# Transformer block with convolution, spatial gating, differential and top-k attention, feed-forward layers

A Trainium2 kernel in raw Bass, and a series of changes to it. Each change is traced through the code, then its result is given.

The kernel streams 189 weight chunks from HBM through four slots: the sync queue loads a chunk, the pool engine splits it into a high and a low part, and the tensor engine multiplies with three matmuls per product. All eight PSUM banks take products, and `NB`, the eighth, takes normalisation sums too. The vector and scalar engines empty the banks, run the causal convolution, gating, normalisation, activation and attention steps, and write the high and low operands of the next product. Every queue is written by hand, and counting semaphores order them: `split_ready` and `chunk_done` guard the weight slots, `evacuated` guards the banks, and pairs such as `mixed` and `mix_used` guard single buffers. Constants such as `C_U` and `E_OUT1` turn a place in the program into the count that a wait needs.

## The inputs

The reference program's inputs, by name, type and shape:

~~~text
x: float32 [1, 512, 1024]
norm1_g: float32 [1, 1024]
w_in: float32 [1, 1024, 2048]
sgu_ln_g: float32 [1, 512]
sgu_ln_b: float32 [1, 512]
sgu_w: float32 [1, 4, 128, 128]
sgu_b: float32 [1, 4, 128]
conv_w: float32 [1, 31, 512]
conv_b: float32 [1, 512]
conv_ln_g: float32 [1, 512]
conv_ln_b: float32 [1, 512]
w_out: float32 [1, 1024, 1024]
norm2_g: float32 [1, 1024]
w_ff1: float32 [1, 1024, 4096]
w_ff2: float32 [1, 4096, 1024]
final_g: float32 [1024]
w_in_2: float32 [1, 1024, 3656]
w_out_2: float32 [1, 1024, 1024]
w_up_2: float32 [1, 1024, 4096]
w_down_2: float32 [1, 4096, 1024]
g_pre_mix_2: float32 [1, 1024]
g_post_mix_2: float32 [1, 1024]
g_pre_mlp_2: float32 [1, 1024]
g_post_mlp_2: float32 [1, 1024]
g_diff_sub_2: float32 [1, 128]
lambda_q1_2: float32 [1, 64]
lambda_k1_2: float32 [1, 64]
lambda_q2_2: float32 [1, 64]
lambda_k2_2: float32 [1, 64]
~~~

## The kernel

This version passes the check below. Parts that the changes do not touch are left out, as marked.

~~~python
from contextlib import ExitStack
import math
import numpy as np
import concourse.bass as bass
from concourse import mybir
F32 = mybir.dt.float32
F32R = mybir.dt.float32r
ALU = mybir.AluOpType
ACT = mybir.ActivationFunctionType
P = 128
D = 1024
S = 512
KT = D // P
TB = S // P
FF = 4 * D
FT = FF // P
FH = FT // 2
TAPS = 31
PAD = TAPS - 1
HEADS = 8
HD = 64
TOPK = 128
DIFF_HEADS = 4
EPS = 1e-6
NEG = -1e30
TAKEN = -3e38
LAM_INIT = 0.8 - 0.6 * math.exp(0.0)
IDX_SCALE = (8 ** -0.5) * (64 ** -0.5)
ATT_SCALE = 64 ** -0.5
SLOTS = 4
POOL_TILES = 2
C_GLU = 0
C_V = C_GLU + 8
C_U = C_V + 4
C_OUT1 = C_U + 4
C_FF1 = C_OUT1 + 8
C_IDXK = C_FF1 + 4 * FH
C_QI = C_IDXK + 1
C_QD = C_QI + 4
C_KD = C_QD + 4
C_VD = C_KD + 4
C_VA = C_VD + 4
C_QA = C_VA + 4
C_KA = C_QA + 4
C_OUT2 = C_KA + 4
C_FF2 = C_OUT2 + 8
CHUNKS = C_FF2 + 4 * FH
# ... lines 48 to 50 left out
E_VD = E_P2 + 13
E_VA = E_VD + 4
E_QA = E_VA + 4
E_OUT2 = E_QA + 8
E_FF2 = E_OUT2 + 8
DIFF_TILES = DIFF_HEADS * TB
TILES = DIFF_TILES + HEADS * TB
STEPS_AFTER = (2, 1, 2, 1, 2, 1, 1, 1)
def tile_of(n):
    if n < DIFF_TILES:
        return True, n // TB, n % TB
    return False, (n - DIFF_TILES) // TB, n % TB
def score_tile(n):
    return 2 * n if n < DIFF_TILES else DIFF_TILES + n
COLS = {}
# ... lines 66 to 71 left out
NCOLS = _at
ROW_LNG, ROW_LNB, ROW_BS, ROW_LAM = 0, S, 2 * S, 3 * S
NROWS = 3 * S + 4 * HD
def build(nc, a):
    ctx = ExitStack()
    with ctx:
        place = [nc.sbuf_base + (-nc.sbuf_base) % 64]
        def size(shape):
            return 4 * int(np.prod(shape[1:]))
        def at(name, shape, dt, offset):
            return nc.alloc_sbuf_tensor_at(name, shape, dt, offset=offset)
        def sb(name, shape, dt=F32):
            offset = place[0]
            place[0] += size(shape) + (-size(shape)) % 32
            return at(name, shape, dt, offset)
        def sem(name):
            return ctx.enter_context(nc.semaphore(name))
# ... lines 89 to 155 left out
        bank = [ctx.enter_context(nc.psum_tensor(f"bank{i}", [P, S], F32)) for i in range(8)]
        NB = bank[7]
# ... lines 158 to 167 left out
        evacuated, down_out = sem("evacuated"), sem("down_out")
        dve_chain = sem("dve_chain")
        sig_ready, glu_ready, conv_step = sem("sig_ready"), sem("glu_ready"), sem("conv_step")
        centered, cm_ready, head_sq, silu_ready = (
            sem("centered"), sem("cm_ready"), sem("head_sq"), sem("silu_ready"))
        u_ready, v_stats, v_std, v_factor, v_normed, v_gained, v_done = (
            sem("u_ready"), sem("v_stats"), sem("v_std"), sem("v_factor"), sem("v_normed"),
            sem("v_gained"), sem("v_done"))
        mixed, mix_used = sem("mixed"), sem("mix_used")
        mixa_high, mixa_low, mixb_high, mixb_low = (
            sem("mixa_high"), sem("mixa_low"), sem("mixb_high"), sem("mixb_low"))
        square_ready, uh_ready, ul_ready = sem("square_ready"), sem("uh_ready"), sem("ul_ready")
        natural_done = sem("natural_done")
        gain_ready, second_mean, lam_dots, x3_ready = (
            sem("gain_ready"), sem("second_mean"), sem("lam_dots"), sem("x3_ready"))
        tables_scaled, rope_step, rope_ready = sem("tables_scaled"), sem("rope_step"), sem("rope_ready")
        rope_moved = [sem("rope_moved_even"), sem("rope_moved_odd")]
        ki_ready, ki_moved, wi_transposed, wnat_ready = (
            sem("ki_ready"), sem("ki_moved"), sem("wi_transposed"), sem("wnat_ready"))
        logit_done, relu_out, score_step, top_step = (
            sem("logit_done"), sem("relu_out"), sem("score_step"), sem("top_step"))
        scores_done, shifted, exp_done, probs_ready, turned, pT_ready, pv_done, o_kept = (
            sem("scores_done"), sem("shifted"), sem("exp_done"), sem("probs_ready"), sem("turned"),
            sem("pT_ready"), sem("pv_done"), sem("o_kept"))
        lam_exp, nlam_ready = sem("lam_exp"), sem("nlam_ready")
        y_scaled, y_gained, x4_step = sem("y_scaled"), sem("y_gained"), sem("x4_step")
        result_step, pool_result, stored = sem("result_step"), sem("pool_result"), sem("stored")
        def col(name, k, n=1):
            return cols[:, COLS[name] + k:COLS[name] + k + n]
        block = ctx.enter_context(nc.Block())
        @block.sync
        def _(sp):
            stream = a["wstream"]
            for k in range(KT):
                for c in {0: (0,), 1: (1,), 7: (2,)}.get(k, ()):
                    sp.dma_start(raw[c][:], stream[c]).then_inc(raw_loaded[c], 16)
                sp.dma_start(x[:, k], a["xT"][k]).then_inc(x_loaded[k], 16)
            sp.dma_start(raw[3][:], stream[3]).then_inc(raw_loaded[3], 16)
            with sp.Fori(1, CHUNKS // SLOTS) as i:
                for c in range(SLOTS):
                    sp.wait_ge(split_ready, i * SLOTS + (c - SLOTS + 1))
                    sp.dma_start(raw[c][:], stream[bass.ds(i * SLOTS + c, 1), :, :].rearrange("a p n -> (a p) n")
                                 ).then_inc(raw_loaded[c], 16)
            for n in range(CHUNKS // SLOTS * SLOTS, CHUNKS):
                sp.wait_ge(split_ready, n - SLOTS + 1)
                sp.dma_start(raw[n % SLOTS][:], stream[n]).then_inc(raw_loaded[n % SLOTS], 16)
            vector_tiles = KT - POOL_TILES
            for k in range(vector_tiles):
# ... lines 216 to 223 left out
        def _(pool):
            nc.gpsimd.memset(ident[:], 0.0).then_inc(consts_ready, 1)
            nc.gpsimd.memset(mask[:], 0.0).then_inc(consts_ready, 1)
            nc.gpsimd.memset(center[:], -1.0 / P).then_inc(consts_ready, 1)
            pool.wait_ge(consts_ready, 3)
            nc.gpsimd.affine_select(out=ident[:], in_=ident[:], compare_op=ALU.not_equal, fill=1.0, base=0,
                                    pattern=[[-1, P]], channel_multiplier=1).then_inc(consts_ready, 1)
# ... lines 231 to 238 left out
            nc.gpsimd.memset(gpad[:, :, 0:PAD], 0.0).then_inc(consts_ready, 1)
            def high(c):
                nc.gpsimd.tensor_scalar(wh[c][:], raw[c][:], 1.0, 1.0, ALU.mult, ALU.mult).then_inc(high_ready, 1)
            def low(c):
                nc.gpsimd.tensor_tensor(wl[c][:], raw[c][:], wh[c][:].bitcast(F32), ALU.subtract
                                        ).then_inc(split_ready, 1)
            for c in range(SLOTS):
                pool.wait_ge(raw_loaded[c], 16)
                high(c)
                pool.wait_ge(high_ready, c + 1)
                low(c)
            pool.wait_ge(sguw_loaded, 16)
            nc.gpsimd.affine_select(out=sguw[:], in_=sguw[:], compare_op=ALU.is_ge, fill=0.0, base=0,
                                    pattern=[[0, 4], [1, P]], channel_multiplier=-1).then_inc(sguw_masked, 1)
            def split_rounds(first, last):
                with pool.Fori(first, last) as i:
                    for c in range(SLOTS):
                        pool.wait_ge(raw_loaded[c], i * 16 + 16)
                        pool.wait_ge(chunk_done, i * SLOTS + (c - SLOTS + 1))
                        pool.sem_inc(slot_open, 1)
                        high(c)
                        pool.wait_ge(high_ready, i * SLOTS + (c + 1))
                        low(c)
            def split_chunk(n):
                pool.wait_ge(raw_loaded[n % SLOTS], 16 * (n // SLOTS + 1))
                pool.wait_ge(chunk_done, n - SLOTS + 1)
                high(n % SLOTS)
                pool.wait_ge(high_ready, n + 1)
                low(n % SLOTS)
            def glu(j):
                pool.wait_ge(sig_ready, j + 1)
                pool.wait_ge(glu_ready, j)
                nc.gpsimd.tensor_tensor(gpad[:, j, PAD:], gpad[:, j, PAD:], tmb[j][:], ALU.mult).then_inc(glu_ready, 1)
            def head_low(h):
                pool.wait_ge(mixb_high, h + 1)
                nc.gpsimd.tensor_tensor(ul[:, 4 + h], tmb[2 + h % 2][:], uh[:, 4 + h].bitcast(F32), ALU.subtract
                                        ).then_inc(mixb_low, 1)
            def v_shift():
                for t in range(TB):
                    pool.wait_ge(v_gained, t + 1)
                    nc.gpsimd.tensor_tensor(vg[:, t], vg[:, t], rows[:, ROW_LNB:ROW_LNB + S], ALU.add
                                            ).then_inc(v_done, 1)
            after_chunk = {C_GLU + 7: lambda: glu(1), C_V + 1: lambda: glu(2), C_U: lambda: glu(3),
                           C_U + 2: lambda: head_low(0), C_OUT1 + 1: v_shift, C_OUT1 + 3: lambda: head_low(1),
                           C_OUT1 + 7: lambda: head_low(2)}
            for n in range(SLOTS, C_FF1):
                split_chunk(n)
                if n in after_chunk:
                    after_chunk[n]()
            split_rounds(C_FF1 // SLOTS, C_FF2 // SLOTS + 1)
            pool.wait_ge(bc_used, 13)
            pool.wait_ge(evacuated, E_FF2)
            pool.wait_ge(y_scaled, 1)
            for k in range(1, KT):
                nc.gpsimd.tensor_tensor(y[:, k], y[:, k], rb[:], ALU.mult).then_inc(y_scaled, 1)
            split_rounds(C_FF2 // SLOTS + 1, CHUNKS // SLOTS)
            for n in range(CHUNKS // SLOTS * SLOTS, CHUNKS):
                split_chunk(n)
            pool.wait_ge(bc_used, 15)
            for j in range(POOL_TILES):
                k = KT - POOL_TILES + j
                nc.gpsimd.tensor_tensor(y[:, k], y[:, k], rb[:], ALU.mult).then_inc(pool_result, 1)
                pool.wait_ge(pool_result, 2 * j + 1)
                nc.gpsimd.tensor_tensor(x[:, k], x[:, k], y[:, k], ALU.add).then_inc(pool_result, 1)
        @block.tensor
        def _(pe):
            mm = nc.tensor.matmul
            def three(out, wh_, wl_, mh, ml, start, stop):
                mm(out, wh_, mh, start=start, stop=False)
                mm(out, wh_, ml, start=False, stop=False)
                return mm(out, wl_, mh, start=False, stop=stop)
            def chunk_transposed(s, out, mh, ml, operand=None, tiles0=0, start=True, stop=True, halfway=None):
                for k in range(8):
# ... lines 312 to 316 left out
                    if k == 3 and halfway is not None:
                        halfway()
                last.then_inc(chunk_done, 1)
            def group_natural(n0, b0, before, between=()):
                for j in range(4):
                    s = (n0 + j) % SLOTS
                    pe.wait_ge(split_ready, n0 + j + 1)
                    for t in range(TB):
# ... lines 325 to 334 left out
                        if j == 3 and t < 3:
                            last.then_inc(natural_done, 1)
                    last.then_inc(chunk_done, 1)
                    for stage in between[j:j + 1]:
                        stage()
            def several(n0, banks, operand, norm_at, norm, evacuated_before=None):
                for k in range(8):
# ... lines 342 to 345 left out
                    for c, b in enumerate(banks):
# ... lines 347 to 352 left out
                        if k == 7:
                            last.then_inc(chunk_done, 1)
            def norm_sums(i, src, which, ready, count, src2=None):
                if i >= 1:
                    pe.wait_ge(bc_used, i)
                pe.wait_ge(ready, count)
                for t in range(TB):
                    last = mm(NB[:, t:t + 1], src[:, t * P:t * P + P], inv[:, which:which + 1], start=True, stop=True)
                if src2 is not None:
                    for t in range(TB):
                        last = mm(NB[:, 4 + t:5 + t], src2[:, t * P:t * P + P], inv[:, which:which + 1],
                                  start=True, stop=True)
                last.then_inc(sums_done, 1)
            def norm_spread(i):
                pe.wait_ge(diag_ready, i + 1)
                mm(NB[:], ones[:], diag[:].rearrange("p a b -> p (a b)"), start=True, stop=True).then_inc(bc_done, 1)
            def conv_center(h):
                if h:
                    pe.wait_ge(cm_ready, h)
                pe.wait_ge(conv_step, (h + 1) * TAPS)
                mm(bank[4][:], center[:], conv_a[:, h % 2], start=True, stop=False)
                mm(bank[4][:], center[:], conv_o[:, h % 2], start=False, stop=True).then_inc(centered, 1)
            def mix_tokens(h):
                if h == 0:
                    pe.wait_ge(sguw_masked, 1)
                    pe.wait_ge(v_done, TB)
                if h >= 2:
                    pe.wait_ge(mix_used, h - 1)
                out = bank[5 + h % 2]
                for c in range(TB):
                    mm(out[:, c * P:c * P + P], vg[:, c, h * P:h * P + P], sguw[:, h], start=True, stop=False)
                    last = mm(out[:, c * P:c * P + P], ones[0:1, :], rows[0:1, ROW_BS + h * P:ROW_BS + h * P + P],
                              start=False, stop=True)
                last.then_inc(mixed, 1)
            pe.wait_ge(consts_ready, 11)
            several(C_GLU, (0, 1), (xl_ready, 0), 7, lambda: norm_sums(0, ss, 0, sq_added, KT))
# ... lines 389 to 395 left out
                    conv_center(0)
            group_natural(C_V, 0, E_V - 4, between=(lambda: norm_sums(1, sq[0], 1, head_sq, 1), lambda: norm_spread(1),
                                                    lambda: None, lambda: conv_center(1)))
            for m in range(4):
                n = C_U + m
                pe.wait_ge(split_ready, n + 1)
                pe.wait_ge(evacuated, n - 3)
                chunk_transposed(n % SLOTS, bank[m][:], xh, xl)
                if m == 0:
                    norm_sums(2, sq[1], 1, head_sq, 2)
                if m == 1:
                    norm_spread(2)
            pe.wait_ge(rows_loaded, 16)
            for h in range(4):
                mix_tokens(h)
            def out1(side, m, ks):
                n = C_OUT1 + 4 * side + m
                pe.wait_ge(split_ready, n + 1)
                for o in range(2):
                    out = 2 * m + o
                    b = (0, 1, 2, 3, 5, 6, 2, 3)[out] if side else out % 4
                    if ks[0] == 0 and side and m == 2:
                        pe.wait_ge(mix_used, 4)
                    elif ks[0] == 0:
                        pe.wait_ge(evacuated, E_OUT1 + (out + 5 if side else out - 3))
                    for k in ks:
                        pe.wait_ge((mixa_low, mixb_low)[side], k + 1)
                        ws = slice(k * 256 + o * P, k * 256 + o * P + P)
                        last = three(bank[b][:], wh[n % SLOTS][:, ws], wl[n % SLOTS][:, ws],
                                     uh[:, 4 * side + k], ul[:, 4 * side + k], k == 0, k == 3)
                if ks[-1] == 3:
                    last.then_inc(chunk_done, 1)
            for m in range(4):
                out1(0, m, range(4))
                if m == 0:
                    conv_center(2)
                if m == 1:
                    norm_sums(3, sq[0], 1, head_sq, 3)
                if m == 2:
                    norm_spread(3)
            conv_center(3)
            out1(1, 0, range(3))
            norm_sums(4, sq[1], 1, head_sq, 4)
            out1(1, 1, range(3))
            norm_spread(4)
            out1(1, 2, range(3))
            for m in range(3):
                out1(1, m, range(3, 4))
            out1(1, 3, range(4))
            def feed_forward(c0, e0, down0, xl0, ul0, i, squares, together):
                for h in range(2):
                    up0 = c0 + 2 * FH * h
                    first = 0
                    if h == 0:
                        first = 1
                        if together:
                            several(up0, (0, 1, 2), (xl_ready, xl0), 7, lambda: norm_sums(i, ss, 0, sq_added, squares),
                                    evacuated_before=e0 - 4)
                        for c in range(3 if together else 0, 4):
                            pe.wait_ge(split_ready, up0 + c + 1)
                            pe.wait_ge(evacuated, e0 + c - 3)
                            chunk_transposed((up0 + c) % SLOTS, bank[c][:], xh, xl,
                                             operand=(xl_ready, xl0) if c == 0 else None,
                                             halfway=(lambda: norm_spread(i)) if together else None)
                            if c == 0:
                                norm_sums(i, ss, 0, sq_added, squares)
                            if c == 1:
                                norm_spread(i)
                    with pe.Fori(first, FH // 4) as r:
                        for c in range(4):
                            pe.wait_ge(split_ready, r * 4 + (up0 + c + 1))
                            pe.wait_ge(evacuated, r * 4 + (e0 + h * FH + c - 3))
                            chunk_transposed((up0 + c) % SLOTS, bank[c][:], xh, xl)
                    dn0 = up0 + FH
                    for c in range(4):
                        o, kk = divmod(c, 2)
                        pe.wait_ge(split_ready, dn0 + c + 1)
                        if kk == 0 and down0 + 8 * h:
                            pe.wait_ge(down_out, down0 + 8 * h + o - 1)
                        chunk_transposed((dn0 + c) % SLOTS, bank[4 + o][:], uh, ul, tiles0=8 * kk,
                                         operand=(ul_ready, ul0 + h * FH + 8 * kk) if o == 0 else None,
                                         start=kk == 0, stop=kk == 1)
                    with pe.Fori(1, 4) as r:
                        for c in range(4):
                            o, kk = divmod(c, 2)
                            pe.wait_ge(split_ready, r * 4 + (dn0 + c + 1))
                            if kk == 0:
                                pe.wait_ge(down_out, r * 2 + (down0 + 8 * h + o - 1))
                            chunk_transposed((dn0 + c) % SLOTS, bank[4 + o][:], uh, ul, tiles0=8 * kk,
                                             start=kk == 0, stop=kk == 1)
            feed_forward(C_FF1, E_FF1, 0, KT, 0, 5, 2 * KT, False)
            def project(n, u, operand=None):
                pe.wait_ge(split_ready, n + 1)
                pe.wait_ge(evacuated, E_P2 + u - 3)
                chunk_transposed(n % SLOTS, bank[u % 4][:], xh, xl, operand=operand)
            def logits(i0):
                for i in range(i0, i0 + 4):
                    tb, h = 1 + i // HEADS, i % HEADS
                    N = (tb + 1) * P
# ... lines 495 to 515 left out
            for t in range(TB):
                last = nc.tensor.transpose(bank[6][:, t * 32:t * 32 + 32], tmp[3][64:96, t * P:t * P + P],
                                           ident[64:96, 64:96])
            last.then_inc(wi_transposed, 1)
            project(C_QI + 3, 4)
            project(C_QD, 5)
# ... lines 522 to 527 left out
            def scores(n):
                diff, h, tb = tile_of(n)
                N = (tb + 1) * P
# ... lines 531 to 601 left out
            for m in range(8):
# ... lines 603 to 606 left out
                for k in range(8):
# ... lines 608 to 611 left out
                    last = three(bank[m % 4][:], wh[n % SLOTS][:, ks], wl[n % SLOTS][:, ks], xh[:, kt], xl[:, kt],
                                 k == 0, k == 7)
                last.then_inc(chunk_done, 1)
            norm_sums(12, ss, 0, sq_added, 5 * KT)
            norm_spread(12)
# ... lines 617 to 620 left out
            for t in range(TB):
                ts = slice(t * P, t * P + P)
                mm(NB[:, t:t + 1], ss[:, ts], inv[:, 0:1], start=True, stop=False)
                last = mm(NB[:, t:t + 1], sq[1][:, ts], inv[:, 0:1], start=False, stop=True)
            last.then_inc(sums_done, 1)
            norm_spread(14)
        @block.scalar
        def _(act):
            A = nc.scalar.activation
            act.dma_start(cols[:], a["cols"]).then_inc(cols_loaded, 16)
            def norm_sd(i):
                act.wait_ge(sums_done, i + 1 if i < 7 else i)
                A(sd[:, 0:TB], NB[:, 0:TB], ACT.Sqrt, bias=eps[:]).then_inc(sd_ready, 1)
            def norm_rb(i, out, first=None):
                act.wait_ge(bc_done, i + 1)
                if first is not None:
                    act.wait_ge(*first)
                A(out[:], NB[:], ACT.Copy).then_inc(bc_used, 1)
            squares = [0]
            def square(src, scale=1.0):
                i = squares[0]
                if i >= 2:
                    act.wait_ge(sq_added, i - 1)
                A(sq[i % 2][:], src, ACT.Square, scale=scale).then_inc(sq_ready, 1)
                squares[0] += 1
# ... lines 646 to 651 left out
            act.dma_start(sguw[:], a["sguw"]).then_inc(sguw_loaded, 16)
            act.dma_start(rows[:], a["rows"].partition_broadcast(P)).then_inc(rows_loaded, 16)
            norm_sd(0)
            norm_rb(0, rb)
            def sigmoid(j):
                act.wait_ge(evacuated, 2 * j + 2)
                A(tmb[j][:], tmp[j][:], ACT.Sigmoid).then_inc(sig_ready, 1)
            def head_in(h):
                act.wait_ge(centered, h + 1)
                if h >= 2:
                    act.wait_ge(bc_used, h)
                    act.wait_ge(sums_done, h)
                A(cm[:, h % 2], bank[4][:], ACT.Copy).then_inc(cm_ready, 1)
                act.wait_ge(cm_ready, h + 1)
                if h < 2:
                    act.wait_ge(sq_added, KT)
                A(sq[h % 2][:], cm[:, h % 2], ACT.Square).then_inc(head_sq, 1)
            def head_out(h):
                act.wait_ge(bc_used, h + 2)
                if h >= 2:
                    act.wait_ge(mixb_low, h - 1)
                else:
                    act.wait_ge(glu_ready, h + 3)
                A(tmb[2 + h % 2][:], tmp[2 + h % 2][:], ACT.Silu, scale=col("conv_g", h), bias=col("conv_lb", h)
                  ).then_inc(silu_ready, 1)
                act.wait_ge(silu_ready, h + 1)
                A(uh[:, 4 + h], tmb[2 + h % 2][:], ACT.Copy).then_inc(mixb_high, 1)
            def u_gelu(j):
                act.wait_ge(evacuated, E_U + j + 1)
                A(ug[:, j], tmp[j % 2][:], ACT.Gelu).then_inc(u_ready, 1)
            def v_gelu(t):
                if t < 3:
                    act.wait_ge(natural_done, t + 1)
                else:
                    act.wait_ge(chunk_done, C_V + 4)
                A(vg[:, t], bank[t][:], ACT.Gelu, scale=rn1[:, t:t + 1]).then_inc(evacuated, 1)
            def a_high(h):
                act.wait_ge(mix_used, h + 1)
                A(uh[:, h], tmb[h % 2][:], ACT.Copy).then_inc(mixa_high, 1)
            sigmoid(0)
# ... lines 692 to 698 left out
                v_gelu(t)
            act.wait_ge(v_stats, TB)
            A(mvs[:, :, 2:3], mvs[:, :, 1:2], ACT.Sqrt, bias=eps[:]).then_inc(v_std, 1)
            head_in(1)
            norm_sd(2)
            act.wait_ge(v_factor, 1)
            for t in range(TB):
                A(vg[:, t], vg[:, t], ACT.Identity, scale=mvs[:, t, 3:4], bias=mvs[:, t, 4:5]).then_inc(v_normed, 1)
            u_gelu(0)
            u_gelu(1)
            head_out(1)
            u_gelu(2)
            u_gelu(3)
            for h in range(4):
                a_high(h)
            head_in(2)
            norm_sd(3)
            head_out(2)
            head_in(3)
            norm_sd(4)
            head_out(3)
            for k in range(KT):
                act.wait_ge(evacuated, E_OUT1 + 8 + k + 1)
                A(xh[:, k], x[:, k], ACT.Copy, scale=col("norm2", k)).then_inc(xh_ready, 1)
                if k == 0:
                    act.wait_ge(sums_done, 5)
                square(x[:, k])
# ... lines 726 to 753 left out
            def move_rope(g, dst, m):
                act.wait_ge(rope_ready, g + 1)
                for hh in range(4):
                    for part in range(2):
                        p0 = 64 * (hh % 2) + 32 * part
                        act.dma_start(dst[p0:p0 + 32, 2 * m + hh // 2], ropey[32 * hh:32 * hh + 32, g % 2, part]
                                      ).then_inc(rope_moved[g % 2], 16)
# ... lines 761 to 768 left out
            def relu(i0):
                for i in range(i0, i0 + 4):
                    N = (2 + i // HEADS) * P
                    act.wait_ge(logit_done, i + 1)
                    if i >= 4:
                        act.wait_ge(score_step, i - 3)
                    else:
                        act.wait_ge(sq_added, 4 * KT)
                    A(relus[i % 4][:, 0:N], bank[4 + i % 4][:, 0:N], ACT.Relu).then_inc(relu_out, 1)
            def natural(dst, n0, before):
                for t in range(TB):
                    if t < 3:
                        act.wait_ge(natural_done, before + t + 1)
                    else:
                        act.wait_ge(chunk_done, n0 + 4)
                    A(dst[:, t], bank[(1 + t) % 4][:], ACT.Copy, scale=rn1[:, t:t + 1]).then_inc(evacuated, 1)
            relu(0)
# ... lines 786 to 796 left out
            def exp(n):
                diff, h, tb = tile_of(n)
                N = (tb + 1) * P
                for e in range(2 if diff else 1):
                    slot = 2 * (n % 3) + e
                    act.wait_ge(shifted, score_tile(n) + e + 1)
                    A(probs[slot][:, 0:N], probs[slot][:, 0:N], ACT.Exp, scale=-1.0, bias=soft[:, slot:slot + 1],
                      accum_out=soft[:, 8 + slot:9 + slot]).then_inc(exp_done, 1)
            def keep_turned(n):
                diff, h, tb = tile_of(n)
                N = (tb + 1) * P
# ... lines 808 to 882 left out
        def _(dve):
            V = nc.vector
            chain = [0]
            def link(ins):
                chain[0] += 1
                ins.then_inc(dve_chain, 1)
                dve.wait_ge(dve_chain, chain[0])
            def mul(out, p, q):
                return V.tensor_tensor(out, p, q, ALU.mult)
            squares = [0]
            lows = [0]
            def add_square(acc, first):
# ... lines 895 to 898 left out
                else:
                    dve.wait_ge(sq_added, i)
                    V.tensor_tensor(acc[:], acc[:], sq[i % 2][:], ALU.add).then_inc(sq_added, 1)
                squares[0] += 1
            def low_part(k, src, gain):
                dve.wait_ge(xh_ready, lows[0] + 1)
                V.scalar_tensor_tensor(out=xl[:, k], in0=src, scalar=gain, in1=xh[:, k].bitcast(F32),
                                       op0=ALU.mult, op1=ALU.subtract).then_inc(xl_ready, 1)
                lows[0] += 1
            def low_of(k, src):
                dve.wait_ge(xh_ready, lows[0] + 1)
                V.tensor_tensor(xl[:, k], src, xh[:, k].bitcast(F32), ALU.subtract).then_inc(xl_ready, 1)
                lows[0] += 1
            def spread(i, r):
                if i:
                    dve.wait_ge(bc_done, i)
                V.tensor_tensor(diag[:], ident[:].unsqueeze(1).to_broadcast([P, TB, P]),
                                r.unsqueeze(2).to_broadcast([P, TB, P]), ALU.mult).then_inc(diag_ready, 1)
            def norm_diag(i, keep=None):
                dve.wait_ge(sd_ready, i + 1)
                if i:
                    dve.wait_ge(diag_ready, i)
                link(V.reciprocal(rn[:, 0:TB], sd[:, 0:TB]))
                if keep is not None:
                    link(V.tensor_copy(keep[:], rn[:, 0:TB]))
                spread(i, rn[:, 0:TB])
# ... lines 925 to 931 left out
            def value(j):
                dve.wait_ge(chunk_done, C_GLU + 2 * j + 1)
                mul(gpad[:, j, PAD:], bank[(2 * j) % 4][:], rb[:]).then_inc(evacuated, 1)
            def gate(j):
                dve.wait_ge(chunk_done, C_GLU + 2 * j + 2)
                mul(tmp[j][:], bank[(2 * j + 1) % 4][:], rb[:]).then_inc(evacuated, 1)
            def glu(j):
                dve.wait_ge(sig_ready, j + 1)
                mul(gpad[:, j, PAD:], gpad[:, j, PAD:], tmb[j][:]).then_inc(glu_ready, 1)
            steps = [0]
            def conv(taps):
                for i in range(steps[0], steps[0] + taps):
                    j, t = divmod(i, TAPS)
                    if t == 0:
                        dve.wait_ge(glu_ready, j + 1)
                        if j >= 2:
                            dve.wait_ge(centered, j - 1)
                    acc = (conv_o if t % 2 else conv_a)[:, j % 2]
                    src = gpad[:, j, t:t + S]
                    w = col("conv_w", j * TAPS + t)
                    if t == 0:
                        ins = V.tensor_scalar(acc, src, w, col("conv_b", j), ALU.mult, ALU.add)
                    elif t == 1:
                        ins = V.tensor_scalar(acc, src, w, None, ALU.mult)
                    else:
                        dve.wait_ge(conv_step, i - 1)
                        ins = V.scalar_tensor_tensor(out=acc, in0=src, scalar=w, in1=acc, op0=ALU.mult, op1=ALU.add)
                    ins.then_inc(conv_step, 1)
                steps[0] += taps
            def u_scale(j):
                dve.wait_ge(chunk_done, C_U + j + 1)
                dve.wait_ge(evacuated, E_U)
                if j >= 2:
                    dve.wait_ge(u_ready, j - 1)
                else:
                    dve.wait_ge(sig_ready, 4)
                mul(tmp[j % 2][:], bank[j % 4][:], rb[:]).then_inc(evacuated, 1)
            def head_scale(h):
                dve.wait_ge(bc_done, h + 2)
                if h >= 2:
                    dve.wait_ge(silu_ready, h - 1)
                mul(tmp[2 + h % 2][:], cm[:, h % 2], NB[:]).then_inc(bc_used, 1)
            def head_low(h):
                dve.wait_ge(mixb_high, h + 1)
                dve.wait_ge(mixb_low, h)
                V.tensor_tensor(ul[:, 4 + h], tmb[2 + h % 2][:], uh[:, 4 + h].bitcast(F32), ALU.subtract
                                ).then_inc(mixb_low, 1)
            def v_moments(t):
                dve.wait_ge(evacuated, E_V + t + 1)
                link(V.bn_stats(stats[:, t, 0:6], vg[:, t]))
                V.bn_aggr(mvs[:, t, 0:2], stats[:, t, 0:6]).then_inc(v_stats, 1)
            def v_factors():
                dve.wait_ge(v_std, 1)
                link(V.reciprocal(mvs[:, :, 3:4], mvs[:, :, 2:3]))
                link(mul(mvs[:, :, 5:6], mvs[:, :, 0:1], mvs[:, :, 3:4]))
                V.tensor_scalar(mvs[:, :, 4:5], mvs[:, :, 5:6], -1.0, None, ALU.mult).then_inc(v_factor, 1)
            def v_gain(t):
                dve.wait_ge(v_normed, t + 1)
                mul(vg[:, t], vg[:, t], rows[:, ROW_LNG:ROW_LNG + S]).then_inc(v_gained, 1)
            def gated(h):
                dve.wait_ge(mixed, h + 1)
                dve.wait_ge(u_ready, h + 1)
                if h >= 2:
                    dve.wait_ge(mixa_low, h - 1)
                mul(tmb[h % 2][:], bank[5 + h % 2][:], ug[:, h]).then_inc(mix_used, 1)
            def gated_low(h):
                dve.wait_ge(mixa_high, h + 1)
                V.tensor_tensor(ul[:, h], tmb[h % 2][:], uh[:, h].bitcast(F32), ALU.subtract).then_inc(mixa_low, 1)
            def out1(k, side):
                dve.wait_ge(chunk_done, C_OUT1 + 4 * side + k // 2 + 1)
                if side:
                    dve.wait_ge(evacuated, E_OUT1 + KT)
                b = (0, 1, 2, 3, 5, 6, 2, 3)[k] if side else k % 4
                V.tensor_tensor(x[:, k], bank[b][:], x[:, k], ALU.add).then_inc(evacuated, 1)
            value(0)
            gate(0)
            glu(0)
            conv(5)
            value(1)
            conv(8)
            gate(1)
            conv(2)
            conv(6)
            value(2)
            conv(8)
            gate(2)
            conv(2)
            conv(6)
            value(3)
            conv(8)
            gate(3)
            conv(2)
            conv(3)
            norm_diag(1)
            conv(4)
            head_scale(0)
            conv(2)
            conv(14)
            dve.wait_ge(rows_loaded, 16)
            for t in range(TB):
                v_moments(t)
            conv(2)
            v_factors()
            conv(3)
            norm_diag(2)
            for t in range(TB):
                v_gain(t)
            u_scale(0)
            conv(4)
            u_scale(1)
            head_scale(1)
            conv(8)
            u_scale(2)
            conv(7)
            u_scale(3)
            conv(2)
            gated(0)
            gated(1)
            gated_low(0)
            gated(2)
            gated_low(1)
            gated(3)
            conv(1)
            gated_low(2)
            gated_low(3)
            rest = 4 * TAPS - steps[0]
            conv(rest - 16)
            out1(0, 0)
            out1(1, 0)
            norm_diag(3)
            conv(4)
            out1(2, 0)
            out1(3, 0)
            head_scale(2)
            conv(8)
            out1(4, 0)
            out1(5, 0)
            conv(4)
            out1(6, 0)
            out1(7, 0)
            norm_diag(4)
            head_scale(3)
            head_low(3)
            for k in range(0, KT, 2):
                for j in (k, k + 1):
                    out1(j, 1)
                for j in (k, k + 1):
                    low_part(j, x[:, j], col("norm2", j))
                    add_square(ss, j == 0)
            norm_diag(5)
            dve.wait_ge(bc_used, 6)
            def hidden(h, e0, u0, up0):
                with dve.Fori(0, FH // 4) as r:
                    for c in range(4):
                        dve.wait_ge(chunk_done, r * 4 + (up0 + c + 1))
                        if u0 or h:
                            dve.wait_ge(uh_ready, r * 4 + (u0 + h * FH + c - 3))
# ... lines 1089 to 1091 left out
                        V.tensor_tensor(ul[:, bass.ds(r * 4 + c, 1), :].rearrange("p a n -> p (a n)"), tmb[c][:],
                                        uh[:, bass.ds(r * 4 + c, 1), :].rearrange("p a n -> p (a n)").bitcast(F32),
                                        ALU.subtract).then_inc(ul_ready, 1)
            def down_loop(dn0, acc, add, done0):
                with dve.Fori(0, 4) as r:
                    for o in range(2):
                        dve.wait_ge(chunk_done, r * 4 + (dn0 + 2 * o + 2))
                        dst = acc[:, bass.ds(r * 2 + o, 1), :].rearrange("p a n -> p (a n)")
                        if add:
                            V.tensor_tensor(dst, bank[4 + o][:], dst, ALU.add).then_inc(down_out, 1)
                        else:
                            V.tensor_copy(dst, bank[4 + o][:]).then_inc(down_out, 1)
            def down_tile(k, dn0, acc, done0):
                dve.wait_ge(chunk_done, dn0 + 2 * k + 2)
                dve.wait_ge(down_out, done0)
                V.tensor_tensor(acc[:, k], bank[4 + k % 2][:], acc[:, k], ALU.add).then_inc(down_out, 1)
            hidden(0, E_FF1, 0, C_FF1)
            down_loop(C_FF1 + FH, x, True, 0)
            hidden(1, E_FF1, 0, C_FF1 + 2 * FH)
            link(V.tensor_scalar(diff_gain[:], col("diff_g", 0), 1.0 - LAM_INIT, None, ALU.mult))
            mul(fgp[:], col("final", 0, 8), col("pre_mix", 0, 8)).then_inc(gain_ready, 1)
            dve.wait_ge(gain_ready, 1)
            for k in range(KT):
# ... lines 1115 to 1130 left out
            link(mul(stats[:, 0, 0:4], rn[:, 0:4], NB[:, 4:8]))
            mul(rn[:, 4:8], stats[:, 0, 0:4], rn[:, 0:4]).then_inc(second_mean, 1)
            dve.wait_ge(sd_ready, 8)
            link(V.reciprocal(stats[:, 1, 0:4], sd[:, 4:8]))
# ... lines 1135 to 1138 left out
            dve.wait_ge(tables_loaded, 32)
            mul(cosr[:], cosr[:], rb[:]).then_inc(tables_scaled, 1)
            mul(sinr[:], sinr[:], rb[:]).then_inc(tables_scaled, 1)
            dve.wait_ge(tables_scaled, 2)
            dve.wait_ge(lam_dots, 2)
            dve.wait_ge(chunk_done, C_IDXK + 1)
            b0 = bank[0]
            link(mul(tmp[0][0:32, :], b0[0:32, :], cosr[0:32, :]))
# ... lines 1147 to 1153 left out
            def rope_first(g, n, first):
                dve.wait_ge(chunk_done, n + 1)
                if g:
                    dve.wait_ge(rope_ready, g)
                else:
                    dve.wait_ge(ki_ready, 1)
                mul(tmp[0][:], first[:], cosr[:]).then_inc(rope_step, 1)
                mul(tmb[3][:], first[:], sinr[:]).then_inc(evacuated, 1)
            def rope_second(g, n, second):
                dve.wait_ge(chunk_done, n + 2)
                mul(tmp[1][:], second[:], sinr[:]).then_inc(rope_step, 1)
                mul(tmp[2][:], second[:], cosr[:]).then_inc(evacuated, 1)
# ... lines 1166 to 1173 left out
            def early_rope(g):
                rope_first(g, C_QI + 2 * g, bank[(2 * g + 1) % 4])
                rope_second(g, C_QI + 2 * g, bank[(2 * g + 2) % 4])
                rope_join(g, E_P2 + 1 + 2 * g)
            def index_scores(i0):
                for i in range(i0, i0 + 4):
                    tb, h = 1 + i // HEADS, i % HEADS
                    N = (tb + 1) * P
# ... lines 1182 to 1195 left out
            def top(rounds):
                for _ in range(rounds):
                    for q in range(3):
                        N = (q + 2) * P
# ... lines 1200 to 1202 left out
                    for q in range(3):
                        N = (q + 2) * P
# ... lines 1205 to 1230 left out
            def shift(n):
                diff, h, tb = tile_of(n)
                N = (tb + 1) * P
# ... lines 1234 to 1243 left out
            def normalise(n):
                diff, h, tb = tile_of(n)
                N = (tb + 1) * P
# ... lines 1247 to 1284 left out
            for c, steps in enumerate(STEPS_AFTER):
# ... lines 1286 to 1298 left out
                if c == 6:
                    dve.wait_ge(top_step, marks[0])
                    for tb in range(1, TB):
                        N = (tb + 1) * P
# ... lines 1303 to 1343 left out
def kernel(**inputs):
# ... lines 1345 to 1348 left out
    def columns(v):
        return np.reshape(v, (-1, P)).T
    def tiles(w, n):
        k, m = w.shape
        return w.reshape(k // P, P, m // n, n).transpose(2, 1, 0, 3).reshape(m // n, P, -1)
    def natural(w):
        return w.reshape(4, 2, P, 512).transpose(0, 2, 1, 3).reshape(4, P, 1024)
    def halves(w):
        return w.reshape(D, 2, 4, 2, 32).transpose(0, 1, 3, 2, 4).reshape(D, 512)
    def down(w):
        return w.reshape(2, 2, 8, P, 8, P).transpose(0, 4, 1, 3, 2, 5).reshape(2, 16, P, 1024)
    def feed_forward(w_up, w_down):
        up, dn = tiles(w_up, P).reshape(2, FH, P, 1024), down(w_down)
        return [up[0], dn[0], up[1], dn[1]]
# ... lines 1363 to 1381 left out
    arrays = {
# ... lines 1383 to 1387 left out
        "cos": np.tile(np.cos(angle), (4, 1)),
        "sin": np.tile(np.sin(angle), (4, 1)),
# ... lines 1390 to 1393 left out
    a = {n: nc.dram_tensor(n, v.shape, mybir.dt.from_np(v.dtype), kind="ExternalInput").ap()
         for n, v in arrays.items()}
    a["out"] = nc.dram_tensor("out", (KT, P, S), F32, kind="ExternalOutput").ap()
# ... lines 1397 to 1400 left out
~~~

## The check

Each version is built for the chip and then run in the instruction-level simulator with its race detector on. The run must end, and the outputs must be finite and agree with the reference within bounds. A version can fail by a data race (a PSUM bank conflict among them), a semaphore race, a deadlock, NaN or inf, wrong values, a read of memory that it has not written, or a refusal by the build. The simulator fills memory that was never written with NaN and refuses most reads of bytes that still belong to an earlier tile.

## Change 1, to the kernel above

~~~diff
--- before.py
+++ after.py
@@ -405,19 +405,22 @@
                     norm_sums(2, sq[1], 1, head_sq, 2)
                 if m == 1:
                     norm_spread(2)
-            pe.wait_ge(rows_loaded, 16)
-            for h in range(4):
-                mix_tokens(h)
+                if m == 2:
+                    pe.wait_ge(rows_loaded, 16)
+                    mix_tokens(0)
+                    mix_tokens(1)
+            mix_tokens(2)
+            mix_tokens(3)
             def out1(side, m, ks):
                 n = C_OUT1 + 4 * side + m
                 pe.wait_ge(split_ready, n + 1)
                 for o in range(2):
                     out = 2 * m + o
-                    b = (0, 1, 2, 3, 5, 6, 2, 3)[out] if side else out % 4
+                    b = (0, 1, 2, 3, 5, 6, 0, 1)[out] if side else out % 4
                     if ks[0] == 0 and side and m == 2:
                         pe.wait_ge(mix_used, 4)
                     elif ks[0] == 0:
-                        pe.wait_ge(evacuated, E_OUT1 + (out + 5 if side else out - 3))
+                        pe.wait_ge(evacuated, E_OUT1 + (out - 3 if not side else out + 5 if m < 2 else out + 3))
                     for k in ks:
                         pe.wait_ge((mixa_low, mixb_low)[side], k + 1)
                         ws = slice(k * 256 + o * P, k * 256 + o * P + P)
@@ -708,9 +711,11 @@
             u_gelu(1)
             head_out(1)
             u_gelu(2)
+            a_high(0)
+            a_high(1)
             u_gelu(3)
-            for h in range(4):
-                a_high(h)
+            a_high(2)
+            a_high(3)
             head_in(2)
             norm_sd(3)
             head_out(2)
@@ -1001,7 +1006,7 @@
                 dve.wait_ge(chunk_done, C_OUT1 + 4 * side + k // 2 + 1)
                 if side:
                     dve.wait_ge(evacuated, E_OUT1 + KT)
-                b = (0, 1, 2, 3, 5, 6, 2, 3)[k] if side else k % 4
+                b = (0, 1, 2, 3, 5, 6, 0, 1)[k] if side else k % 4
                 V.tensor_tensor(x[:, k], bank[b][:], x[:, k], ALU.add).then_inc(evacuated, 1)
             value(0)
             gate(0)
@@ -1021,18 +1026,16 @@
             conv(8)
             gate(3)
             conv(2)
-            conv(3)
             norm_diag(1)
-            conv(4)
+            conv(7)
             head_scale(0)
             conv(2)
             conv(14)
             dve.wait_ge(rows_loaded, 16)
             for t in range(TB):
                 v_moments(t)
-            conv(2)
+            conv(3)
             v_factors()
-            conv(3)
             norm_diag(2)
             for t in range(TB):
                 v_gain(t)
@@ -1042,24 +1045,24 @@
             head_scale(1)
             conv(8)
             u_scale(2)
-            conv(7)
-            u_scale(3)
-            conv(2)
             gated(0)
             gated(1)
+            conv(3)
             gated_low(0)
+            gated_low(1)
+            u_scale(3)
+            conv(1)
             gated(2)
-            gated_low(1)
             gated(3)
             conv(1)
             gated_low(2)
             gated_low(3)
             rest = 4 * TAPS - steps[0]
-            conv(rest - 16)
+            conv(rest - 20)
             out1(0, 0)
             out1(1, 0)
             norm_diag(3)
-            conv(4)
+            conv(8)
             out1(2, 0)
             out1(3, 0)
             head_scale(2)
~~~

The change runs `mix_tokens` earlier, reorders the gating on three engines, and moves the last two second-side `out1` tiles to banks 0 and 1. Two things are to be checked: whether `v_done` can reach `TB` before chunk `C_U + 3` is multiplied, and whether the `evacuated` count awaited before `feed_forward` writes `bank[0]` and `bank[1]` covers the `out1` reads of those banks.

`v_done` is raised by `v_shift`, which the pool runs after `split_chunk(17)`, the entry `C_OUT1 + 1`. That split waits for `chunk_done` 14, so chunks 12 and 13 (`m` 0 and 1) suffice. The four `v_gain` calls that feed it stand before `u_scale(0)`. `mix_tokens(0)` gets its four counts without chunk 15.

`evacuated` takes 8 increments from `value` and `gate`, 4 from `v_gelu` and 4 from `u_scale`, so `E_OUT1` is 16. First-side `out1` brings it to 24, second-side tile `k` to 25 + `k`, and `E_FF1` is 32. `feed_forward` enters `bank[0]` on `pe.wait_ge(evacuated, e0 + c - 3)`, which is 29 and covers tiles 0 to 4.

The new table makes `out1(6, 1)` a reader of `bank[0]`, and its count is 31. `low_part` for the first six tiles precedes it on the vector queue, so early `xl_ready` counts do not order it either. A tensor write and a vector read of one bank stand unordered, which the Trainium skill's PSUM page calls a collision that the hardware does not arbitrate.

Verdict: it fails with a data race.

Result: the version failed with a data race.

~~~text
PsumBankConflict: PSUM bank conflict (core 0): DVE READ(bank0) and the earlier PE WRITE(bank0) both use PSUM bank 0, partitions 0-31, and nothing orders them: the earlier instruction is PE instruction #656 and engine DVE is only synchronized with PE instructions through #641. Two engines may not access one 2048-byte PSUM bank within the same 32-partition quadrant at the same time, reads included and whether or not their bytes overlap (here partitions 0-127 on PE and 0-127 on DVE): the bank is one single-ported RAM per partition and the hardware does not arbitrate. On trn2 the NEFF runs to completion and NRT reports TRAINIUM_NC_ERROR_TYPE_PSUM_COLLISION (NRT_EXEC_COMPLETED_WITH_ERR, code 1004), a colliding read can return corrupted data and a colliding Activation or DVE write is mostly dropped; measured for every pairing of a PE write, an Activation read or write and a DVE read or write in one block, clean across quadrants and across banks. Order the two with a semaphore wait, or put them on different banks. (neuron-cc's scheduler fences such pairs, in a pass concourse does not run; Tile serializes the accesses to each PSUM bank.)
[cut]
~~~

## Change 2, to the kernel above

~~~diff
--- before.py
+++ after.py
@@ -405,9 +405,12 @@
                     norm_sums(2, sq[1], 1, head_sq, 2)
                 if m == 1:
                     norm_spread(2)
-            pe.wait_ge(rows_loaded, 16)
-            for h in range(4):
-                mix_tokens(h)
+                if m == 2:
+                    pe.wait_ge(rows_loaded, 16)
+                    mix_tokens(0)
+                    mix_tokens(1)
+            mix_tokens(2)
+            mix_tokens(3)
             def out1(side, m, ks):
                 n = C_OUT1 + 4 * side + m
                 pe.wait_ge(split_ready, n + 1)
@@ -708,9 +711,11 @@
             u_gelu(1)
             head_out(1)
             u_gelu(2)
+            a_high(0)
+            a_high(1)
             u_gelu(3)
-            for h in range(4):
-                a_high(h)
+            a_high(2)
+            a_high(3)
             head_in(2)
             norm_sd(3)
             head_out(2)
@@ -1021,18 +1026,16 @@
             conv(8)
             gate(3)
             conv(2)
-            conv(3)
             norm_diag(1)
-            conv(4)
+            conv(7)
             head_scale(0)
             conv(2)
             conv(14)
             dve.wait_ge(rows_loaded, 16)
             for t in range(TB):
                 v_moments(t)
-            conv(2)
+            conv(3)
             v_factors()
-            conv(3)
             norm_diag(2)
             for t in range(TB):
                 v_gain(t)
@@ -1042,24 +1045,24 @@
             head_scale(1)
             conv(8)
             u_scale(2)
-            conv(7)
-            u_scale(3)
-            conv(2)
             gated(0)
             gated(1)
+            conv(3)
             gated_low(0)
+            gated_low(1)
+            u_scale(3)
+            conv(1)
             gated(2)
-            gated_low(1)
             gated(3)
             conv(1)
             gated_low(2)
             gated_low(3)
             rest = 4 * TAPS - steps[0]
-            conv(rest - 16)
+            conv(rest - 20)
             out1(0, 0)
             out1(1, 0)
             norm_diag(3)
-            conv(4)
+            conv(8)
             out1(2, 0)
             out1(3, 0)
             head_scale(2)
~~~

The change runs `mix_tokens(0)` and `mix_tokens(1)` before the last `C_U` chunk and reorders `a_high`, `gated`, `u_scale` and the `conv` batches to match. Two things are to be checked: whether `v_done` can reach `TB` without chunk `C_U + 3` being done, and whether the waits among `gated`, `a_high`, `gated_low` and `u_gelu` form no cycle in the new order.

`v_shift` is the pool's entry for `C_OUT1 + 1`, chunk 17, and `split_chunk(17)` waits for `chunk_done` 14. Chunks 12 and 13 give that. The four `v_gained` counts come from `v_gain`, ahead of `u_scale(0)` on the vector engine. `v_done` reaches 4 with chunk 15 still to be multiplied.

The vector engine now runs `gated(0)`, `gated(1)`, `gated_low(0)`, `gated_low(1)`, `u_scale(3)`, `gated(2)`, `gated(3)`. The first two need `mixed` 2 and `u_ready` 2. The two `gated_low` calls need `mixa_high` 1 and 2, from `a_high(0)` and `a_high(1)`, which the scalar queue holds before `u_gelu(3)`, so neither waits on `u_scale(3)`. Chunk 15 needs no `mix_used`. `mix_tokens(2)` and `mix_tokens(3)` need `mix_used` 1 and 2. `gated(3)` needs `u_ready` 4, after `u_scale(3)`. No wait points backwards.

The `conv` batches give 47 steps before `norm_diag(1)`, then 43, then 14, 8, 8 and 4: 124 in all. `norm_diag(3)` stands after step 104, past the 93 of `conv_center(2)`, and `conv_center(3)` gets its 124.

Verdict: it passes the check.

Result: the version passed the check.

## Change 3, on top of change 2

~~~diff
--- before.py
+++ after.py
@@ -293,7 +293,11 @@
                 nc.gpsimd.tensor_tensor(y[:, k], y[:, k], rb[:], ALU.mult).then_inc(y_scaled, 1)
             split_rounds(C_FF2 // SLOTS + 1, CHUNKS // SLOTS)
             for n in range(CHUNKS // SLOTS * SLOTS, CHUNKS):
-                split_chunk(n)
+                pool.wait_ge(raw_loaded[n % SLOTS], 16 * (n // SLOTS + 1))
+                pool.wait_ge(chunk_done, n - SLOTS + 1)
+                high(n % SLOTS)
+                pool.wait_ge(high_ready, n + 1)
+                low(n % SLOTS)
             pool.wait_ge(bc_used, 15)
             for j in range(POOL_TILES):
                 k = KT - POOL_TILES + j
@@ -415,16 +419,13 @@
                 n = C_OUT1 + 4 * side + m
                 pe.wait_ge(split_ready, n + 1)
                 for o in range(2):
-                    out = 2 * m + o
-                    b = (0, 1, 2, 3, 5, 6, 2, 3)[out] if side else out % 4
-                    if ks[0] == 0 and side and m == 2:
-                        pe.wait_ge(mix_used, 4)
-                    elif ks[0] == 0:
-                        pe.wait_ge(evacuated, E_OUT1 + (out + 5 if side else out - 3))
+                    used = E_OUT1 + 8 * side + 2 * m + o
+                    if ks[0] == 0:
+                        pe.wait_ge(evacuated, used - 3)
                     for k in ks:
                         pe.wait_ge((mixa_low, mixb_low)[side], k + 1)
                         ws = slice(k * 256 + o * P, k * 256 + o * P + P)
-                        last = three(bank[b][:], wh[n % SLOTS][:, ws], wl[n % SLOTS][:, ws],
+                        last = three(bank[used % 4][:], wh[n % SLOTS][:, ws], wl[n % SLOTS][:, ws],
                                      uh[:, 4 * side + k], ul[:, 4 * side + k], k == 0, k == 3)
                 if ks[-1] == 3:
                     last.then_inc(chunk_done, 1)
@@ -441,10 +442,10 @@
             norm_sums(4, sq[1], 1, head_sq, 4)
             out1(1, 1, range(3))
             norm_spread(4)
-            out1(1, 2, range(3))
-            for m in range(3):
+            for m in range(2):
                 out1(1, m, range(3, 4))
-            out1(1, 3, range(4))
+            for m in range(2, 4):
+                out1(1, m, range(4))
             def feed_forward(c0, e0, down0, xl0, ul0, i, squares, together):
                 for h in range(2):
                     up0 = c0 + 2 * FH * h
@@ -673,8 +674,6 @@
                 act.wait_ge(bc_used, h + 2)
                 if h >= 2:
                     act.wait_ge(mixb_low, h - 1)
-                else:
-                    act.wait_ge(glu_ready, h + 3)
                 A(tmb[2 + h % 2][:], tmp[2 + h % 2][:], ACT.Silu, scale=col("conv_g", h), bias=col("conv_lb", h)
                   ).then_inc(silu_ready, 1)
                 act.wait_ge(silu_ready, h + 1)
@@ -978,7 +977,6 @@
                 mul(tmp[2 + h % 2][:], cm[:, h % 2], NB[:]).then_inc(bc_used, 1)
             def head_low(h):
                 dve.wait_ge(mixb_high, h + 1)
-                dve.wait_ge(mixb_low, h)
                 V.tensor_tensor(ul[:, 4 + h], tmb[2 + h % 2][:], uh[:, 4 + h].bitcast(F32), ALU.subtract
                                 ).then_inc(mixb_low, 1)
             def v_moments(t):
@@ -992,7 +990,8 @@
                 V.tensor_scalar(mvs[:, :, 4:5], mvs[:, :, 5:6], -1.0, None, ALU.mult).then_inc(v_factor, 1)
             def v_gain(t):
                 dve.wait_ge(v_normed, t + 1)
-                mul(vg[:, t], vg[:, t], rows[:, ROW_LNG:ROW_LNG + S]).then_inc(v_gained, 1)
+                link(mul(vg[:, t], vg[:, t], rows[:, ROW_LNG:ROW_LNG + S]))
+                V.tensor_tensor(vg[:, t], vg[:, t], rows[:, ROW_LNB:ROW_LNB + S], ALU.add).then_inc(v_done, 1)
             def gated(h):
                 dve.wait_ge(mixed, h + 1)
                 dve.wait_ge(u_ready, h + 1)
@@ -1006,8 +1005,7 @@
                 dve.wait_ge(chunk_done, C_OUT1 + 4 * side + k // 2 + 1)
                 if side:
                     dve.wait_ge(evacuated, E_OUT1 + KT)
-                b = (0, 1, 2, 3, 5, 6, 2, 3)[k] if side else k % 4
-                V.tensor_tensor(x[:, k], bank[b][:], x[:, k], ALU.add).then_inc(evacuated, 1)
+                V.tensor_tensor(x[:, k], bank[k % 4][:], x[:, k], ALU.add).then_inc(evacuated, 1)
             value(0)
             gate(0)
             glu(0)
@@ -1016,20 +1014,24 @@
             conv(8)
             gate(1)
             conv(2)
+            glu(1)
             conv(6)
             value(2)
             conv(8)
             gate(2)
             conv(2)
+            glu(2)
             conv(6)
             value(3)
             conv(8)
             gate(3)
             conv(2)
+            glu(3)
             norm_diag(1)
             conv(7)
             head_scale(0)
             conv(2)
+            head_low(0)
             conv(14)
             dve.wait_ge(rows_loaded, 16)
             for t in range(TB):
@@ -1045,6 +1047,7 @@
             head_scale(1)
             conv(8)
             u_scale(2)
+            head_low(1)
             gated(0)
             gated(1)
             conv(3)
@@ -1069,6 +1072,7 @@
             conv(8)
             out1(4, 0)
             out1(5, 0)
+            head_low(2)
             conv(4)
             out1(6, 0)
             out1(7, 0)
~~~

The change adds `glu`, `head_low` and the `ROW_LNB` addition to the vector stream, drops two waits, and puts `out1` on four rotating banks. Two things are to be checked: whether every `v_gained` count that `v_shift` awaits is reached, and whether each slice of `gpad`, `vg` and `ul` receives its update exactly once across the vector and pool streams.

`v_gain` used to end in `.then_inc(v_gained, 1)`. Its product now goes through `link`, which raises `dve_chain`, and the added `ROW_LNB` instruction raises `v_done`. `v_shift` is still the pool's entry for `C_OUT1 + 1` and awaits `v_gained` 1, a count with no remaining printed source, so the pool would park there. That is a second fault: it lies behind `split_chunk(17)`, and the pool meets another entry first.

The pool's table still holds `C_GLU + 7: lambda: glu(1)`, reached after chunk 7. The vector stream now runs its own `glu(1)` after `gate(1)` and `conv(2)`. Both multiply `gpad[:, 1, PAD:]` by `tmb[1]` in place.

The pool's copy waits for `sig_ready` 2 and `glu_ready` 1. The first comes from `sigmoid(1)`, which needs `evacuated` 4, the increment of `gate(1)`. The second comes from the vector engine's `glu(0)`. Both are met before the vector engine's `glu(1)`, two `conv` steps behind `gate(1)`. Two read-modify-writes of one slice run unordered, and the gate is applied twice.

Verdict: it fails with a data race.

Result: the version failed with a data race.

~~~text
RaceCondition: Single-core race (core 0)
READ(gpad_104) without proper synchronization with prior op WRITE(gpad_104) which is DVE instruction #40, but this READ is only synchronized with DVE instructions through #37.
Prior Instruction I-5825 : DVE TensorTensor wait:S[sig_ready]>=2 out=[dt.float32@gpad_104_set+572:[[2168, 128], [1, 512]]] in=[dt.float32@gpad_104_set+572:[[2168, 128], [1, 512]], dt.float32@tmb1_87_set:[[512, 128], [1, 512]]] op=AluOpType.mult  update:S[glu_ready]++1
Current Instruction I-261 :  PL TensorTensor wait:S[glu_ready]>=1 out=[dt.float32@gpad_104_set+572:[[2168, 128], [1, 512]]] in=[dt.float32@gpad_104_set+572:[[2168, 128], [1, 512]], dt.float32@tmb1_87_set:[[512, 128], [1, 512]]] op=AluOpType.mult  update:S[glu_ready]++1
~~~

## Change 4, on top of change 2

~~~diff
--- before.py
+++ after.py
@@ -1045,14 +1045,14 @@
             head_scale(1)
             conv(8)
             u_scale(2)
+            conv(7)
+            u_scale(3)
+            conv(2)
             gated(0)
             gated(1)
-            conv(3)
             gated_low(0)
+            gated(2)
             gated_low(1)
-            u_scale(3)
-            conv(1)
-            gated(2)
             gated(3)
             conv(1)
             gated_low(2)
~~~

The change moves `u_scale(3)` and nine `conv` steps ahead of `gated(0)` on the vector engine and interleaves `gated` with `gated_low`. Two things are to be checked: whether `u_scale(3)` can get `chunk_done` for `C_U + 3` before any `mix_used` increment, and whether `gated(2)` and `gated(3)` overwrite `tmb[0]` and `tmb[1]` only after `a_high` and `gated_low` have read them.

`u_scale(3)` waits for `chunk_done` 16 and `u_ready` 2. On the tensor queue chunk 15 follows `mix_tokens(0)` and `mix_tokens(1)`, and `pe.wait_ge(mix_used, h - 1)` applies only for `h >= 2`. Those two need `v_done` 4, whose `v_gain` source stands before `u_scale(0)`. `u_gelu(1)` supplies `u_ready` 2 ahead of any `a_high`. So `u_scale(3)` proceeds with `mix_used` at 0.

`gated(2)` writes `tmb[0]` after `dve.wait_ge(mixa_low, h - 1)`, here 1, the increment of `gated_low(0)`. That step had itself waited for `mixa_high` 1, so `a_high(0)` had finished reading. `gated(3)` needs `mixa_low` 2 from `gated_low(1)`, which had waited for `a_high(1)`. Both readers of each buffer are done. `gated(2)` takes `u_ready` 3 from `u_gelu(2)`, and `gated(3)` takes `u_ready` 4 from `u_gelu(3)`, which follows `a_high(1)` and needs only the earlier `u_scale(3)`.

The `conv` count is 85 at `u_scale(2)`, then 7, 2 and 1 make 95. Step 93 now precedes `gated(0)`; its `glu_ready` 4 comes from the pool's `glu(3)` after `split_chunk(12)`, and its `centered` 2 from `conv_center(1)`, ahead of chunk 12 on the tensor queue. `rest` is 29, spent as 9, 8, 8 and 4, so it ends at 124.

Verdict: it passes the check.

Result: the version passed the check.

## Change 5, on top of change 2

~~~diff
--- before.py
+++ after.py
@@ -673,8 +673,6 @@
                 act.wait_ge(bc_used, h + 2)
                 if h >= 2:
                     act.wait_ge(mixb_low, h - 1)
-                else:
-                    act.wait_ge(glu_ready, h + 3)
                 A(tmb[2 + h % 2][:], tmp[2 + h % 2][:], ACT.Silu, scale=col("conv_g", h), bias=col("conv_lb", h)
                   ).then_inc(silu_ready, 1)
                 act.wait_ge(silu_ready, h + 1)
@@ -1006,7 +1004,7 @@
                 dve.wait_ge(chunk_done, C_OUT1 + 4 * side + k // 2 + 1)
                 if side:
                     dve.wait_ge(evacuated, E_OUT1 + KT)
-                b = (0, 1, 2, 3, 5, 6, 2, 3)[k] if side else k % 4
+                b = (0, 1, 2, 3, 5, 6, 0, 1)[k] if side else k % 4
                 V.tensor_tensor(x[:, k], bank[b][:], x[:, k], ALU.add).then_inc(evacuated, 1)
             value(0)
             gate(0)
@@ -1026,8 +1024,9 @@
             conv(8)
             gate(3)
             conv(2)
+            conv(3)
             norm_diag(1)
-            conv(7)
+            conv(4)
             head_scale(0)
             conv(2)
             conv(14)
@@ -1045,24 +1044,24 @@
             head_scale(1)
             conv(8)
             u_scale(2)
+            conv(7)
+            u_scale(3)
+            conv(2)
             gated(0)
             gated(1)
-            conv(3)
             gated_low(0)
+            gated(2)
             gated_low(1)
-            u_scale(3)
-            conv(1)
-            gated(2)
             gated(3)
             conv(1)
             gated_low(2)
             gated_low(3)
             rest = 4 * TAPS - steps[0]
-            conv(rest - 20)
+            conv(rest - 16)
             out1(0, 0)
             out1(1, 0)
             norm_diag(3)
-            conv(8)
+            conv(4)
             out1(2, 0)
             out1(3, 0)
             head_scale(2)
~~~

The change drops the `glu_ready` wait in `head_out`, edits the bank table in the vector engine's `out1`, and reorders `conv` and gating steps. Two things are to be checked: whether the pool's `glu` has finished reading `tmb[2]` and `tmb[3]` before `head_out` overwrites them, and whether both `out1` functions name the same bank for each second-side tile.

`head_out(0)` writes `tmb[2]` with its `Silu`, and for `h` below 2 its only wait is now `act.wait_ge(bc_used, h + 2)`, a count of 2. `norm_rb(0, rb)` gives the first increment and `head_scale(0)` the second. The pool's `glu(2)` reads `tmb[2]`, is issued right after `split_chunk(9)`, and raises `glu_ready` to 3.

Two chains lead to `head_scale(0)`. On the vector engine 54 `conv` steps precede it; steps 31 to 53 belong to `j` 1, so the highest `glu_ready` awaited is 2. On the tensor engine `norm_spread(1)` follows chunk 9, which needs `split_ready` 10, the increment of `low` for that chunk. `glu(2)` comes after that `low` on the pool queue, so neither chain covers it. The scalar engine can overwrite `tmb[2]` while `glu(2)` is still reading.

The bank tables also disagree. The tensor engine's ends in `2, 3)` and the vector engine's in `0, 1)`, so `out1(6, 1)` would take the wrong bank. That second fault lies at chunk 23, long after `head_out(0)`.

Verdict: it fails with a data race.

Result: the version failed with a data race.

~~~text
RaceCondition: Single-core race (core 0)
WRITE(tmb2_88) without proper synchronization with prior op READ(tmb2_88) which is Pool instruction #39, but this WRITE is only synchronized with Pool instructions through #38.
Prior Instruction I-274 :  PL TensorTensor wait:S[glu_ready]>=2 out=[dt.float32@gpad_104_set+1114:[[2168, 128], [1, 512]]] in=[dt.float32@gpad_104_set+1114:[[2168, 128], [1, 512]], dt.float32@tmb2_88_set:[[512, 128], [1, 512]]] op=AluOpType.mult  update:S[glu_ready]++1
Current Instruction I-4677 : ACT Activation wait:S[bc_used]>=2 out=[dt.float32@tmb2_88_set:[[512, 128], [1, 512]]] in=[dt.float32@tmp2_84_set:[[512, 128], [1, 512]], dt.float32@cols_72_set+64:[[193, 128], [1, 1]], dt.float32@cols_72_set+60:[[193, 128], [1, 1]], 0] func=ActivationFunctionType.Silu  update:S[silu_ready]++1
~~~

## Change 6, on top of change 2

~~~diff
--- before.py
+++ after.py
@@ -1026,8 +1026,9 @@
             conv(8)
             gate(3)
             conv(2)
+            conv(3)
             norm_diag(1)
-            conv(7)
+            conv(4)
             head_scale(0)
             conv(2)
             conv(14)
~~~

The change splits a seven-step `conv` batch so that three of its steps precede `norm_diag(1)` and four follow it. Two things are to be checked: whether the three earlier steps need nothing that awaits `diag_ready` from `norm_diag(1)`, and whether `steps[0]` stands at the same value by `head_scale(0)`, so that later `conv_step` and `centered` counts still match.

`steps[0]` stands at 47 when the split batch begins: 5, 8, 2, 6, 8, 2, 6, 8 and 2. The three early steps are 47 to 49, all in `j` 1 with `t` from 16 to 18. For `t` above 1 the only wait is `dve.wait_ge(conv_step, i - 1)`, which earlier vector steps supply; `glu_ready` 2 was awaited at step 31, and `centered` is awaited only for `j >= 2`. None needs `diag_ready`, `bc_done` or a further tensor result. They read `gpad[:, 1]` and write `conv_a[:, 1]` and `conv_o[:, 1]`, while `norm_diag(1)` reads `sd` and writes `rn` and `diag`, so the two share no buffer.

After `norm_diag(1)` the batch of four covers steps 50 to 53. At `head_scale(0)` the counter is 54, the same sum as one batch of seven. The next `conv(2)` and `conv(14)` run from 54 to 70, which passes the 62 that `conv_center(1)` awaits. `rest` is computed from the same `steps[0]` later, so the total stays 124 and every `centered` wait keeps its partner.

Verdict: it passes the check.

Result: the version passed the check.

## Change 7, to the kernel above

~~~diff
--- before.py
+++ after.py
@@ -293,7 +293,11 @@
                 nc.gpsimd.tensor_tensor(y[:, k], y[:, k], rb[:], ALU.mult).then_inc(y_scaled, 1)
             split_rounds(C_FF2 // SLOTS + 1, CHUNKS // SLOTS)
             for n in range(CHUNKS // SLOTS * SLOTS, CHUNKS):
-                split_chunk(n)
+                pool.wait_ge(raw_loaded[n % SLOTS], 16 * (n // SLOTS + 1))
+                pool.wait_ge(chunk_done, n - SLOTS + 1)
+                high(n % SLOTS)
+                pool.wait_ge(high_ready, n + 1)
+                low(n % SLOTS)
             pool.wait_ge(bc_used, 15)
             for j in range(POOL_TILES):
                 k = KT - POOL_TILES + j
@@ -405,9 +409,12 @@
                     norm_sums(2, sq[1], 1, head_sq, 2)
                 if m == 1:
                     norm_spread(2)
-            pe.wait_ge(rows_loaded, 16)
-            for h in range(4):
-                mix_tokens(h)
+                if m == 2:
+                    pe.wait_ge(rows_loaded, 16)
+                    mix_tokens(0)
+                    mix_tokens(1)
+            mix_tokens(2)
+            mix_tokens(3)
             def out1(side, m, ks):
                 n = C_OUT1 + 4 * side + m
                 pe.wait_ge(split_ready, n + 1)
~~~

The change writes out the body of `split_chunk` in the final pool loop and issues `mix_tokens(0)` and `mix_tokens(1)` before the last `C_U` chunk. Two things are to be checked: whether the written-out lines keep the waits and increments of `split_chunk`, and whether `v_done` can reach `TB` and `u_scale(3)` can proceed with the vector and scalar orders unchanged.

`CHUNKS` is 189, so the final pool loop has one trip, `n` 188. `split_chunk(188)` waits for `raw_loaded[0]` 768 and `chunk_done` 185, calls `high(0)`, waits for `high_ready` 189 and calls `low(0)`. The written-out lines hold the same two waits, the same `high`, the same third wait and the same `low`, so `high_ready` and `split_ready` each gain one as they did.

`v_done` comes from `v_shift`, after `split_chunk(17)`, whose `chunk_done` wait is 14. Chunks 12 and 13 precede `m == 2`, and `v_gain` precedes `u_scale(0)`, so `mix_tokens(0)` is fed without chunk 15. `mix_tokens(0)` and `mix_tokens(1)` write `bank[5]` and `bank[6]` and await no `mix_used`, so chunk 15 follows into `bank[3]`.

The vector engine runs `u_scale(3)` before `gated(0)`. It needs `chunk_done` 16 and `u_ready` 2, both available. `u_gelu(3)` then gets `evacuated` 16, and the four `a_high` calls behind it take `mix_used` from `gated`. `mix_tokens(2)` needs only `gated(0)`, so each wait rests on an earlier step.

Verdict: it passes the check.

Result: the version passed the check.
